# A change to a kernel

A Trainium2 kernel in Tile. Each change is traced through the code before it is run; then its result is given, and at the end why.

## The inputs

From the reference program:

~~~python
D_MODEL = 1024
BATCH = 1
SEQ = 1024
DEPTH = 2
A_HEADS = 4
A_KEY_DIM = 128
A_VAL_DIM = 128
A_KEY_WIDTH = A_HEADS * A_KEY_DIM
A_WIDTH = A_HEADS * A_VAL_DIM
HGRN_CHUNK = 64
B_WIDTH = D_MODEL - A_WIDTH
B_BLOCKS = 8
B_BLOCK_DIM = B_WIDTH // B_BLOCKS
B_CONV = 4
RG_C = 8.0
C_HEADS = 16
C_HEAD_DIM = D_MODEL // C_HEADS
Q_BLOCK = 128
D_FF = 2816
FFN_CONV = 3
EPS = 1e-6
N_EVEN = (DEPTH + 1) // 2
N_ODD = DEPTH // 2
EVEN_SIZES = (A_KEY_WIDTH, A_KEY_WIDTH, A_WIDTH, A_WIDTH, B_WIDTH, B_WIDTH)
EVEN_IN = sum(EVEN_SIZES)
ODD_SIZES = (D_MODEL, D_MODEL, D_MODEL, C_HEADS)
ODD_IN = sum(ODD_SIZES)
kernel_name = 'hybrid_hgrn2_rglru_fox_convffn'
_drawn_inputs = setup_inputs
def setup_inputs(seed: int = 0) -> dict:
    key = jax.random.key(seed)
    ks = jax.random.split(key, 20)
    f32 = jnp.float32
    nrm = jax.random.normal
    a0 = jax.random.uniform(ks[11], (N_EVEN, B_WIDTH), f32, 0.9 ** (1.0 / RG_C), 0.999 ** (1.0 / RG_C))
    return {
        'x': nrm(ks[0], (BATCH, SEQ, D_MODEL), f32),
        'norm_gains': 1.0 + 0.1 * nrm(ks[1], (DEPTH, 4, D_MODEL), f32),
        'even_w_in': nrm(ks[2], (N_EVEN, D_MODEL, EVEN_IN), f32) * D_MODEL ** -0.5,
        'hgrn_lb_logits': 0.1 * nrm(ks[3], (DEPTH + 1, A_KEY_WIDTH), f32),
        'hgrn_norm': 1.0 + 0.1 * nrm(ks[4], (N_EVEN, A_WIDTH), f32),
        'rg_conv_w': nrm(ks[5], (N_EVEN, B_CONV, B_WIDTH), f32) * B_CONV ** -0.5,
        'rg_conv_b': 0.01 * nrm(ks[6], (N_EVEN, B_WIDTH), f32),
        'rg_wa': nrm(ks[7], (N_EVEN, B_BLOCKS, B_BLOCK_DIM, B_BLOCK_DIM), f32) * B_BLOCK_DIM ** -0.5,
        'rg_ba': 0.01 * nrm(ks[8], (N_EVEN, B_WIDTH), f32),
        'rg_wx': nrm(ks[9], (N_EVEN, B_BLOCKS, B_BLOCK_DIM, B_BLOCK_DIM), f32) * B_BLOCK_DIM ** -0.5,
        'rg_bx': 0.01 * nrm(ks[10], (N_EVEN, B_WIDTH), f32),
        'rg_lambda': jnp.log(a0) - jnp.log1p(-a0),
        'even_w_out': nrm(ks[12], (N_EVEN, A_WIDTH + B_WIDTH, D_MODEL), f32) * (A_WIDTH + B_WIDTH) ** -0.5,
        'odd_w_in': nrm(ks[13], (N_ODD, D_MODEL, ODD_IN), f32) * D_MODEL ** -0.5,
        'fox_f_bias': jax.random.uniform(ks[14], (N_ODD, C_HEADS), f32, 1.0, 5.0),
        'odd_w_out': nrm(ks[15], (N_ODD, D_MODEL, D_MODEL), f32) * D_MODEL ** -0.5,
        'ffn_w_up': nrm(ks[16], (DEPTH, D_MODEL, 2 * D_FF), f32) * D_MODEL ** -0.5,
        'ffn_conv_w': nrm(ks[17], (DEPTH, FFN_CONV, 2 * D_FF), f32) * FFN_CONV ** -0.5,
        'ffn_conv_b': 0.01 * nrm(ks[18], (DEPTH, 2 * D_FF), f32),
        'ffn_w_down': nrm(ks[19], (DEPTH, D_FF, D_MODEL), f32) * D_FF ** -0.5,
    }
def setup_inputs(seed=0):
    import zlib
    import numpy as np
    out = dict(_drawn_inputs(seed))
    spreads = {}
    factors = {'hgrn_lb_logits': 8.0, 'rg_ba': 34.946, 'rg_bx': 25.755, 'ffn_conv_b': 4.76}
    for name, (base, spread) in spreads.items():
        noise = np.random.default_rng([zlib.crc32(name.encode()), seed]).standard_normal(out[name].shape)
        drawn = base * np.exp(spread * noise) if base else spread * noise
        out[name] = __import__('jax').numpy.asarray(drawn.astype(out[name].dtype))
    for name, factor in factors.items():
        out[name] = (out[name] * factor).astype(out[name].dtype)
    return out
~~~

## The kernel

This version passes the check below. Parts that the changes do not touch are left out, as marked.

~~~python
from contextlib import ExitStack
import concourse.bass as bass
import concourse.tile as tile
from concourse import mybir
from concourse.masks import make_identity
from concourse._compat import with_exitstack
F32 = mybir.dt.float32
F32R = mybir.dt.float32r
I32 = mybir.dt.int32
BF16 = mybir.dt.bfloat16
U8 = mybir.dt.uint8
AF = mybir.ActivationFunctionType
# ... lines 13 to 16 left out
P = 128
D = 1024
T = 1024
KT = D // P
HT = 512
NH = T // HT
DFF = 2816
FT = DFF // P
EPS = 1e-6
NEG = -3.0e38
NSLOT = 23
NHALF = 11
KDEL, SDEL, GDEL, YDEL = 26, 8, 14, 20
ALT = ("query",)
PASSES = ((0, 1), (2,), (3,))
@with_exitstack
def hybrid_kernel(
# ... lines 34 to 58 stand in the diff
    act, dve, pe, pool = nc.scalar, nc.vector, nc.tensor, nc.gpsimd
    const = ctx.enter_context(tc.tile_pool(name="const", bufs=1))
    dram = ctx.enter_context(tc.tile_pool(name="dram", bufs=1, space=DRAM))
    hpool = ctx.enter_context(tc.tile_pool(name="hpool", bufs=4))
# ... lines 63 to 65 left out
    wp = ctx.enter_context(tc.tile_pool(name="wp", bufs=4))
    small = ctx.enter_context(tc.tile_pool(name="small", bufs=3))
    psp = ctx.enter_context(tc.tile_pool(name="psp", bufs=2, space=PSUM))
    low = [False]
    def slot(name, shape=(P, D), dt=F32):
        return spool.tile(list(shape), dt, tag="s4", name=name)
    def half_slot(name, shape=(P, HT), dt=F32):
        return mpool.tile(list(shape), dt, tag="s2", name=name)
    def bank(name):
        return psp.tile([P, HT], F32, tag="b4", name=name, bufs=4)
    def pj():
        return psp.tile([P, HT], F32, tag="pj", name="pj")
    def tr():
        return psp.tile([P, 4, P], F32, tag="tr", name="tr")
    def scoped(name, bufs, space=None):
        kw = {} if space is None else {"space": space}
        return tc.tile_pool(name=name, bufs=bufs, reuse_waits="tile", **kw)
    x_rows = [x[0, t * P : (t + 1) * P, :] for t in range(8)]
    out_rows = [out[0, t * P : (t + 1) * P, :] for t in range(8)]
    mids = [
# ... lines 86 to 88 left out
    ident = const.tile([P, P], F32, name="ident")
    make_identity(nc, ident)
    def rsqrt(v, n, tagp):
        y = small.tile([P, n], F32, tag=f"ry{n}", name=f"ry_{tagp}")
        c = small.tile([P, n], F32, tag=f"rc{n}", name=f"rc_{tagp}")
        dve.tensor_scalar(
            out=y.bitcast(I32), in0=v.bitcast(I32), scalar1=-0.5, scalar2=float(0x5F3759DF),
            op0=ALU.mult, op1=ALU.add,
        )
        for _ in range(3):
            dve.tensor_tensor(out=c, in0=y, in1=y, op=ALU.mult)
            dve.scalar_tensor_tensor(out=c, in0=c, scalar=-0.5, in1=v, op0=ALU.mult, op1=ALU.mult)
            dve.scalar_tensor_tensor(out=y, in0=c, scalar=1.5, in1=y, op0=ALU.add, op1=ALU.mult)
        return y
# ... lines 103 to 111 left out
    def load_split(src, a, alloc=None):
        b = HT // a
        raw = rawp.tile([P, a, b], F32, tag="raw", name="raw")
        nc.sync.dma_start(out=raw, in_=src)
        if alloc is None:
            hl = wp.tile([P, 2, a, b], F32R, tag="hl", name="hl")
        else:
            hl = alloc([P, 2, a, b])
        act.copy(hl[:, 0], raw)
        (pool if low[0] else dve).tensor_tensor(out=hl[:, 1], in0=raw, in1=hl[:, 0].bitcast(F32), op=ALU.subtract)
        return hl
    def split(hi, lo, src):
        act.copy(hi, src)
        dve.tensor_tensor(out=lo, in0=src, in1=hi.bitcast(F32), op=ALU.subtract)
    def mm3(o, wh, wl, xh, xl, start, stop):
# ... lines 127 to 135 stand in the diff
            w = wt[k // 4]
            mm3(o, w[:, 0, k % 4], w[:, 1, k % 4], hh[:, k, :], hl[:, k, :], k == 0, k == KT - 1)
            yield
    def proj_cols(o, wt, h, half):
        for _ in proj_steps(o, wt, h, half):
            pass
    def new_h():
        return [
            tuple(hpool.tile([P, KT, HT], F32R, tag="hT", name=f"h{s}{i}") for s in "hl")
            for i in range(NH)
        ]
    def gain_bcast(l, i):
# ... lines 148 to 154 stand in the diff
        ss = small.tile([P, n], F32, tag=f"m{n}", name="ss")
        srcs = parts if isinstance(parts, list) else [parts]
        if len(srcs) == 2:
            dve.tensor_tensor(out=ss, in0=srcs[0], in1=srcs[1], op=ALU.add)
            dve.tensor_scalar(out=ss, in0=ss, scalar1=1.0 / D, scalar2=EPS, op0=ALU.mult, op1=ALU.add)
# ... lines 160 to 173 stand in the diff
                cs = slice(q * HT, (q + 1) * HT)
                dve.scalar_tensor_tensor(
                    out=hts[i][:, cs], in0=xts[i][:, cs], scalar=rs[:, i : i + 1], in1=g[q],
                    op0=ALU.mult, op1=ALU.mult,
                )
        return hts
    def turn_rows(ts, hts, h):
        for t, ht in zip(ts, hts):
            hh, hl = h[t // 4]
            c0 = (t % 4) * P
            for q in range(2):
                tp = tr()
                for k in range(4):
                    pe.transpose(tp[:, k, :], ht[:, (4 * q + k) * P : (4 * q + k + 1) * P], ident)
                split(hh[:, 4 * q : 4 * q + 4, c0 : c0 + P], hl[:, 4 * q : 4 * q + 4, c0 : c0 + P], tp)
    def pre_norm(ts, xts, g, h):
        turn_rows(ts, norm_rows(xts, g), h)
    def tok_proj(half, tiles, wsrc, xsrc, gpost, dst, tail, early, passes=((0, 1, 2, 3),), beside=None, part=None, kept={}):
# ... lines 192 to 204 left out
        acc = {tt: bank("dn") for tt in range(4)}
# ... lines 206 to 218 left out
        def gains(tts):
            for tt in tts:
                dve.tensor_tensor(out=y1[tt][:, HT:], in0=acc[tt], in1=gpost[1], op=ALU.mult)
        for ps in passes:
            if part:
                acc = dict(enumerate([pj(), pj()] + [tr().rearrange("p a b -> p (a b)") for _ in range(2)]))
                product(1, acc, [nk - 1])
            else:
                acc = {tt: bank("dn") for tt in ps}
# ... lines 228 to 231 left out
            for n in range(0, len(ps), 2):
                tts = ps[n : n + 2]
                xts = []
# ... lines 235 to 237 left out
                rs = moments(len(tts), [ss0[:, cols], ss1[:, cols]])
                if not early:
                    gains(tts)
                for i, tt in enumerate(tts):
                    xt = slot("xt")
# ... lines 243 to 254 left out
                tail([4 * half + tt for tt in tts], xts)
    def tail_to(hn, g):
        return lambda ts, xts: pre_norm(ts, xts, g, hn)
    def ffn(l, h, xsrc, dst, tail):
        gpost = gain_bcast(l, 3)
        cw = cws[l]
        for half in range(NH):
            acts = []
            for f in range(FT):
                low[0] = f < 4
# ... lines 265 to 271 stand in the diff
                    act.activation(
                        out=y, in_=u, func=AF.Identity, scale=cw[:, 2, c : c + 1], bias=cw[:, 3, c : c + 1]
                    )
                    for d in (1, 2):
                        wcol = cw[:, 2 - d, c : c + 1]
                        dve.scalar_tensor_tensor(
                            out=y[:, d:], in0=u[:, : HT - d], scalar=wcol, in1=y[:, d:],
                            op0=ALU.mult, op1=ALU.add,
                        )
                        if half:
                            dve.scalar_tensor_tensor(
                                out=y[:, :d], in0=halo[:, c, 2 - d :], scalar=wcol, in1=y[:, :d],
                                op0=ALU.mult, op1=ALU.add,
# ... lines 285 to 287 left out
                    conv.append(y)
                gt, vl = conv
                act.activation(out=gt, in_=gt, func=AF.Gelu_apprx_tanh)
                dve.tensor_tensor(out=gt, in0=gt, in1=vl, op=ALU.mult)
# ... lines 292 to 298 stand in the diff
            room = [hpool.tile([P, 4, 2, 1, HT], F32R, tag="hT", name="wk") for _ in range(4)]
            kept = {}
            def keep(k):
                if k < 16:
                    kept[k] = load_split(wsrc(k, 1), 1, lambda shape: room[k // 4][:, k % 4])
# ... lines 304 to 321 stand in the diff
    later = []
    def after(n, fn):
        later.append([n, fn])
    def run_later(force=False):
        for it in later:
            it[0] -= 1
        while later:
            due = [it for it in later if force or it[0] <= 0]
            if not due:
                break
            for it in due:
# ... lines 333 to 356 stand in the diff
        dve.tensor_tensor(out=mx, in0=mx, in1=lbv[:, 2], op=ALU.max)
        ex = small.tile([P, 3, 4], F32, tag="ex", name="ex", bufs=1)
        for i in range(3):
            dve.tensor_tensor(out=ex[:, i], in0=lbv[:, i], in1=mx, op=ALU.subtract)
        act.activation(out=ex, in_=ex, func=AF.Exp)
        dve.tensor_tensor(out=mx, in0=ex[:, 0], in1=ex[:, 1], op=ALU.add)
        dve.tensor_tensor(out=mx, in0=mx, in1=ex[:, 2], op=ALU.add)
        dve.reciprocal(out=mx, in_=mx)
        dve.tensor_tensor(out=mx, in0=ex[:, 0], in1=mx, op=ALU.mult)
        for i, (a, b) in enumerate(((0.5, 0.5), (-0.5, 0.5), (0.5, -0.5))):
            dve.tensor_scalar(out=fgc[:, i], in0=mx, scalar1=a, scalar2=b, op0=ALU.mult, op1=ALU.add)
        for dst, src in ((hg, vec[:, 12:16]), (rba, vec[:, 36:40]), (rbx, vec[:, 40:44])):
            dve.tensor_scalar(out=dst, in0=src, scalar1=0.5, scalar2=None, op0=ALU.mult)
    def decay_vectors():
        lam = vec[:, 44:48]
        e = small.tile([P, 4], F32, tag="se", name="se", bufs=1)
        a1 = small.tile([P, 4], F32, tag="sa", name="sa", bufs=1)
        a2 = small.tile([P, 4], F32, tag="sb", name="sb", bufs=1)
        dve.scalar_tensor_tensor(out=e, in0=lam, scalar=-1.0, in1=lam, op0=ALU.mult, op1=ALU.min)
        act.activation(out=e, in_=e, func=AF.Exp)
        log1p_into(sph, e, a1, a2)
        dve.tensor_scalar(out=a1, in0=lam, scalar1=-1.0, scalar2=0.0, op0=ALU.mult, op1=ALU.max)
# ... lines 379 to 409 stand in the diff
        pool.affine_select(
            out=mtmp, in_=mtmp, pattern=[[64, 2], [1, 64]], compare_op=ALU.is_ge, fill=0.0,
            base=0, channel_multiplier=-1,
        )
        pool.affine_select(
            out=mtmp, in_=mtmp, pattern=[[-64, 2], [0, 64]], compare_op=ALU.is_ge, fill=0.0,
            base=0, channel_multiplier=1,
        )
        for i in range(4):
            dve.tensor_copy(mask[:, i, :], mtmp.rearrange("p a b -> p (a b)"))
        for z in scz:
            pool.memset(z, 0.0)
    def hgrn_blocks(hd):
        tiles = {}
        c0, c1, n1 = (fgc[:, i, hd : hd + 1] for i in range(3))
        prev = [None]
        def both(nm):
            if nm not in tiles:
# ... lines 428 to 434 stand in the diff
                decays(slice(0, 2))
        def decays(hs_):
            fg, k1, kh, b = (both(nm)[:, hs_].rearrange("p h c -> p (h c)") for nm in ("fg", "k1", "kh", "b"))
            n = hs_.stop - hs_.start
            dve.tensor_scalar(out=kh, in0=fg, scalar1=n1, scalar2=c1, op0=ALU.mult, op1=ALU.add)
            dve.tensor_scalar(out=fg, in0=fg, scalar1=c1, scalar2=c0, op0=ALU.mult, op1=ALU.add)
            act.activation(out=fg, in_=fg, func=AF.Ln)
            for i in range(n):
                cs = slice(i * HT, (i + 1) * HT)
                dve.tensor_tensor_scan(b[:, cs], rst, fg[:, cs], 0.0, ALU.mult, ALU.add)
            act.activation(out=fg, in_=b, func=AF.Exp)
            act.activation(out=k1, in_=b, func=AF.Exp, scale=-1.0)
            dve.tensor_tensor(out=k1, in0=k1, in1=kh, op=ALU.mult)
            b3 = b.rearrange("p (n c) -> p n c", c=64)
            dve.tensor_tensor(out=b3, in0=b3[:, :, 63:64].to_broadcast([P, 8 * n, 64]), in1=b3, op=ALU.subtract)
            act.activation(out=b, in_=b, func=AF.Exp)
            dve.tensor_tensor(out=kh, in0=kh, in1=b, op=ALU.mult)
            def turn(half):
                kT = tr()
                for i in range(4):
                    pe.transpose(kT[:, i, :], both("kh")[:, half, i * P : (i + 1) * P], ident)
                act.copy(both("kt")[:, half], kT.rearrange("p a b -> p (a b)"))
# ... lines 457 to 469 stand in the diff
                    pe.transpose(t[:, i, :], vT[:, i * P : (i + 1) * P], ident)
# ... lines 471 to 477 stand in the diff
            kt, v = (t.rearrange("p (a b) -> p a b", b=P) for t in (kt, v))
            st = tr()
            for i in range(4):
                cs = slice(i * P, (i + 1) * P)
                pe.matmul(st[:, i, :], k1[:, cs], q[:, cs], start=True, stop=True)
            sc = scz[half]
            dve.copy_predicated(sc, mask, st)
            ups = [bank("u").rearrange("p (a b) -> p a b", b=P) for _ in range(2)]
            for n in range(8):
                r0 = 64 * (n % 2)
                pe.matmul(
                    ups[n % 2][:, n // 2, :], kt[r0 : r0 + 64, n // 2, :], v[r0 : r0 + 64, n // 2, :],
                    start=True, stop=True,
                )
            states = []
            for n in range(8):
                states.append(prev[0])
                if n % 4 == 0:
                    sg4 = half_slot("S", (P, 4, P))
                s = sg4[:, n % 4, :]
                u = ups[n % 2][:, n // 2, :]
                if prev[0] is None:
                    dve.tensor_copy(s, u)
                else:
                    dve.scalar_tensor_tensor(
                        out=s, in0=prev[0], scalar=fg[:, 64 * n + 63 : 64 * n + 64], in1=u,
                        op0=ALU.mult, op1=ALU.add,
                    )
                prev[0] = s
            after(8, lambda: combine(half, states))
        def combine(half, states):
            q, sg, sc = both("q")[:, half], both("sg")[:, half], scz[half]
            v = both("v")[:, half].rearrange("p (a b) -> p a b", b=P)
            om = bank("om").rearrange("p (a b) -> p a b", b=P)
            for i in range(4):
                pe.matmul(om[:, i, :], sc[:, i, :], v[:, i, :], start=True, stop=False, skip_group_check=True)
                for e2 in range(2):
# ... lines 515 to 517 left out
                    c0 = i * P + 64 * e2
# ... lines 519 to 524 left out
            ss = small.tile([P, 4], F32, tag="ss4", name="ss4")
            dve.tensor_reduce(out=ss, in_=on, axis=AX.X, op=ALU.add)
            dve.tensor_scalar(out=ss, in0=ss, scalar1=1.0 / P, scalar2=EPS, op0=ALU.mult, op1=ALU.add)
            rs = rsqrt(ss, 4, "hg")
            dve.tensor_tensor(out=on, in0=om, in1=rs.unsqueeze(2).to_broadcast([P, 4, P]), op=ALU.mult)
            def finish():
                oT = tr()
                for i in range(4):
                    pe.transpose(oT[:, i, :], on[:, i, :], ident)
                dve.scalar_tensor_tensor(
                    out=sg, in0=sg, scalar=1.0, in1=oT.rearrange("p a b -> p (a b)"), op0=ALU.add, op1=ALU.mult
                )
                m = mix[hd][half] = slot("mix", (P, 2, HT), F32R)
                g_c = hg[:, hd : hd + 1]
                act.mul(m[:, 0], sg, g_c)
                dve.scalar_tensor_tensor(
# ... lines 541 to 556 stand in the diff
                dve.scalar_tensor_tensor(
                    out=xf[:, d:], in0=o[:, : HT - d], scalar=wcol, in1=xf[:, d:], op0=ALU.mult, op1=ALU.add
                )
                if half:
                    dve.scalar_tensor_tensor(
                        out=xf[:, :d], in0=rh[:, c, 3 - d :], scalar=wcol, in1=xf[:, :d],
                        op0=ALU.mult, op1=ALU.add,
                    )
            if not half:
# ... lines 566 to 572 stand in the diff
            if not half:
                return
            ra, ix, a, w = (t.rearrange("p h c -> p (h c)") for t in (gas, gxs, xfs, ws))
            dve.scalar_tensor_tensor(out=ix, in0=ix, scalar=1.0, in1=a, op0=ALU.add, op1=ALU.mult)
            act.activation(out=a, in_=ra, func=AF.Exp, scale=spn[:, cc], bias=spn[:, cc])
            act.activation(out=ra, in_=ra, func=AF.Tanh, scale=sph[:, cc], bias=sph[:, cc])
            dve.tensor_tensor(out=w, in0=a, in1=a, op=ALU.mult)
            dve.scalar_tensor_tensor(out=w, in0=w, scalar=1.0, in1=ra, op0=ALU.add, op1=ALU.mult)
            act.activation(out=w, in_=w, func=AF.Sqrt)
# ... lines 582 to 637 stand in the diff
    tail = tail_to(h2, gain_bcast(0, 2))
# ... lines 639 to 649 stand in the diff
    zd = dram.tile([16, T], F32, tag="zd", name="zd")
    gs = {}
    def gate_setup():
# ... lines 653 to 666 stand in the diff
            base=0, channel_multiplier=-1,
        )
        pool.affine_select(
# ... lines 670 to 672 left out
        onr = gs["crs"][:, 4, :]
        pool.tensor_copy(onr, ones)
# ... lines 675 to 677 left out
    def gate_logits(half):
        wf = gs["wf"]
        o = pj()
        hh, hl = h3[half]
        for k in range(KT):
            pe.matmul(o, wf[:, k, :], hh[:, k, :], start=(k == 0), stop=False)
            pe.matmul(o, wf[:, k, :], hl[:, k, :], start=False, stop=(k == KT - 1))
        zt = half_slot("zt", (16, HT))
        act.copy(zt, o[32:48, :])
# ... lines 687 to 693 stand in the diff
        log1p_into(ls, e, s1, s2)
        dve.tensor_scalar(out=z, in0=z, scalar1=0.0, scalar2=None, op0=ALU.min)
        dve.scalar_tensor_tensor(out=ls, in0=ls, scalar=-2.0, in1=z, op0=ALU.mult, op1=ALU.add)
        dve.tensor_tensor_scan(s1, ones, ls, 0.0, ALU.mult, ALU.add)
    def gate_rows():
        s1, pfx, c, crs = gs["seg"][2], gs["seg"][6], gs["seg"][7], gs["crs"]
        off = pj()
        pe.matmul(off[:, 0:2], pfx, s1[:, P - 2 : P], start=True, stop=True)
        offs = small.tile([P, 1], F32, tag="offs", name="offs", bufs=1)
# ... lines 703 to 719 left out
        if (par, nm) not in bufs:
# ... lines 721 to 737 left out
    def evac_k(j, half, o):
        cs = slice(half * HT, (half + 1) * HT)
        k1, k2 = proj[j]["k"]
# ... lines 741 to 747 left out
    def evac_v(j, half, o):
        vT = half_slot("vT")
        act.copy(vT, o)
        vs = proj[j]["v"]
        def finish():
            t = tr() if j == 7 else pj().rearrange("p (a b) -> p a b", b=P)
            for i in range(4):
                pe.transpose(t[:, i, :], vT[:, i * P : (i + 1) * P], ident)
            kb = slice(4 * half, 4 * half + 4)
            for i in range(2):
                mine, oth = MINE[i], MINE[1 - i]
                split(vs[i][:, kb, mine], vs[i][:, kb, oth], t[:, :, mine])
            if half:
# ... lines 761 to 767 stand in the diff
        def fetch(nm):
# ... lines 769 to 775 stand in the diff
                fetch(nm)
        for nm, half in order:
            if nm not in ws:
                fetch(nm)
            o = bank("pr") if j == 0 and nm == "q" else pj()
            for _ in proj_steps(o, ws[nm], h3, half):
                run_later()
                yield
            EVAC[nm](j, half, o)
            if nm == "k" and half:
# ... lines 786 to 789 left out
        for nm, src in (("q", qa), ("k", ka)):
# ... lines 791 to 795 left out
    def attention():
        groups = [(j, i, g4) for j in range(8) for i, g4 in (GORD if j < 7 else GLAST)]
        units, pieces = [], []
        for gi, (j, i, g4) in enumerate(groups):
            first = len(units)
# ... lines 801 to 812 left out
        outs = {}
        pend = []
        def score(gi, b, c0):
            j, i, g4 = groups[gi]
            q1, q2 = (proj[j]["q"][n][i] for n in range(2))
            k1, k2 = (proj[j]["k"][n][i] for n in range(2))
            nk = (b + 1) * P
            qs = slice(b * P, nk)
            st = prs[gi].setdefault(b, {"lgs": []})
            if c0 == 0:
                st["nm"] = small.tile([P, 2], F32, tag="nm", name="nm", bufs=6)
                st["sm"] = small.tile([P, 2], F32, tag="sm", name="sm", bufs=6)
                st["p"] = slot("pl") if b >= 4 else half_slot("ps")
            nm, sm, p = st["nm"], st["sm"], st["p"]
# ... lines 827 to 866 left out
        def weigh_unit(gi, u, pt, n):
# ... lines 868 to 886 left out
            if last:
# ... lines 888 to 890 left out
                c0 = 256 * (g4 % 2)
                nc.sync.dma_start(out=od[j][g4 // 2][mine, c0 : c0 + 256], in_=ot[mine, :])
        at = 0
        for n in range(len(units) + 1):
            while at < len(pieces) and pieces[at][0] <= n:
                _, gi, b, c0 = pieces[at]
# ... lines 897 to 899 left out
            if n < len(units):
                yield groups[units[n][0]][0], "t", n
                pend.append(turn_unit(*units[n]))
            if len(pend) == 2 or n == len(units):
                yield groups[pend[0][0]][0], "w", n
                weigh_unit(*pend.pop(0))
    ms = [[None] * 8 for _ in range(NH)]
    part = []
    EARLY = 2
    def load_mix(half, j):
        m = ms[half][j] = slot("m1", (P, 2, HT), F32R)
        oj = rawp.tile([P, HT], F32, tag="raw", name="oj")
# ... lines 912 to 919 stand in the diff
        def fetch():
# ... lines 921 to 927 stand in the diff
            if k == 0:
                acc = [pj() for _ in range(2)]
            if len(ready) < len(turns):
                fetch()
            w, m = ready[n], ms[0][k]
            for i in range(2):
                ah, al = (m[:, e, (t0 + i) * P : (t0 + i + 1) * P] for e in range(2))
                mm3(acc[i], ah, al, w[:, 0, 0], w[:, 1, 0], k == 0, k == 6)
                yield
# ... lines 937 to 944 left out
        for _ in early_out():
# ... lines 946 to 950 left out
        for _ in range(n):
# ... lines 952 to 955 left out
    first = project(0, [(nm, half) for half in range(NH) for nm in "qkv"])
# ... lines 957 to 959 left out
    def tail_attention(ts, xts):
        hts = norm_rows(xts, g3)
# ... lines 962 to 974 left out
    for _ in first:
# ... lines 976 to 1001 left out
    low[0] = False
    h4 = new_h()
    gpost = gain_bcast(1, 1)
    tail = tail_to(h4, gain_bcast(1, 2))
# ... lines 1006 to 1022 stand in the diff
    import concourse.tile as _tile
    from concourse import mybir as _mybir
# ... lines 1025 to 1032 stand in the diff
        dt = _mybir.dt.from_np(_np.dtype(dtype))
        args.append(nc.dram_tensor(f"out_{i}_dram", shape, dt, kind="ExternalOutput").ap())
    with _tile.TileContext(nc) as tc:
        hybrid_kernel(tc, *args)
# ... lines 1037 to 1039 left out
~~~

## The check

Each version is built for the chip and then run in the instruction-level simulator with its race detector on. The run must end, and the outputs must be finite and agree with the reference within bounds. A version can fail by a data race, a semaphore race, a deadlock, NaN or inf, wrong values, a read of memory that it has not written, or a refusal by the build. The simulator fills memory that was never written with NaN and refuses most reads of bytes that still belong to an earlier tile. Tile gives a tile its slot at its first write; tiles of one tag take their slots in the order in which the code first writes them, while other ready work may be reordered; a deadlock over slots is found when the kernel is built.

## Change 1, to the kernel above

~~~diff
--- before.py
+++ after.py
@@ -34,25 +34,20 @@
     ctx: ExitStack,
     tc: tile.TileContext,
     x: bass.AP,
-    norm_gains: bass.AP,
-    even_w_in: bass.AP,
-    hgrn_lb_logits: bass.AP,
-    hgrn_norm: bass.AP,
-    rg_conv_w: bass.AP,
-    rg_conv_b: bass.AP,
-    rg_wa: bass.AP,
-    rg_ba: bass.AP,
-    rg_wx: bass.AP,
-    rg_bx: bass.AP,
-    rg_lambda: bass.AP,
-    even_w_out: bass.AP,
-    odd_w_in: bass.AP,
-    fox_f_bias: bass.AP,
-    odd_w_out: bass.AP,
-    ffn_w_up: bass.AP,
-    ffn_conv_w: bass.AP,
-    ffn_conv_b: bass.AP,
-    ffn_w_down: bass.AP,
+    x_cols: bass.AP,
+    gains: bass.AP,
+    vecs: bass.AP,
+    conv: bass.AP,
+    fox_bias: bass.AP,
+    w_first: bass.AP,
+    w_mix: bass.AP,
+    w_gates: bass.AP,
+    w_out0: bass.AP,
+    w_qkv: bass.AP,
+    w_forget: bass.AP,
+    w_out1: bass.AP,
+    w_up: bass.AP,
+    w_down: bass.AP,
     out: bass.AP,
 ):
     nc = tc.nc
@@ -127,9 +122,8 @@
         pe.matmul(o, wh, xh, start=start, stop=False)
         pe.matmul(o, wh, xl, start=False, stop=False)
         pe.matmul(o, wl, xh, start=False, stop=stop)
-    def load_cols(w, c0, alloc=None):
-        wr = w[:, c0 : c0 + P].rearrange("(k p) c -> p k c", p=P)
-        return [load_split(wr[:, 4 * i : 4 * i + 4, :], 4, alloc) for i in range(2)]
+    def load_cols(w, alloc=None):
+        return [load_split(w[i].rearrange("p (k c) -> p k c", k=4), 4, alloc) for i in range(2)]
     def proj_steps(o, wt, h, half):
         hh, hl = h[half]
         for k in range(KT):
@@ -148,7 +142,7 @@
         gs = []
         for n in range(2):
             g = half_slot(f"gain{l}{i}")
-            nc.gpsimd.dma_start(out=g, in_=norm_gains[l, i, n * HT : (n + 1) * HT].partition_broadcast(P))
+            nc.gpsimd.dma_start(out=g, in_=gains[l, i, n * HT : (n + 1) * HT].partition_broadcast(P))
             gs.append(g)
         return gs
     def moments(n, parts):
@@ -160,14 +154,14 @@
         else:
             dve.tensor_scalar(out=ss, in0=srcs[0], scalar1=1.0 / D, scalar2=EPS, op0=ALU.mult, op1=ALU.add)
         return rsqrt(ss, n, "m")
-    def norm_rows(xts, g, inplace=False):
+    def norm_rows(xts, g):
         n = len(xts)
         ss = small.tile([P, n], F32, tag=f"ss{n}", name="ss")
         hts = []
         for i in range(n):
-            ht = half_slot("sq", (P, D), BF16) if inplace else slot("ht")
+            ht = slot("ht")
             act.activation(out=ht, in_=xts[i], func=AF.Square, accum_out=ss[:, i : i + 1])
-            hts.append(xts[i] if inplace else ht)
+            hts.append(ht)
         rs = moments(n, ss)
         for i in range(n):
             for q in range(2):
@@ -265,7 +259,7 @@
                 conv = []
                 for s in range(2):
                     c = s * FT + f
-                    wt = load_cols(ffn_w_up[l], c * P)
+                    wt = load_cols(w_up[l, c])
                     u = pj()
                     proj_cols(u, wt, h, half)
                     y = half_slot("cv")
@@ -292,7 +286,7 @@
                 a = slot("act", (P, 2, HT), F32R)
                 split(a[:, 0], a[:, 1], gt)
                 acts.append(a)
-            wsrc = lambda k, nh: ffn_w_down[l, k * P : (k + 1) * P, nh * HT : (nh + 1) * HT].unsqueeze(1)
+            wsrc = lambda k, nh: w_down[l, k * P : (k + 1) * P, nh * HT : (nh + 1) * HT].unsqueeze(1)
             if l == 0 or half == 0:
                 tok_proj(half, acts, wsrc, xsrc, gpost, dst, tail, True)
                 continue
@@ -304,18 +298,17 @@
             tok_proj(half, acts, wsrc, xsrc, gpost, dst, tail, False, passes=PASSES, beside=keep, kept=kept)
     fgc = const.tile([P, 3, 4], F32, name="fgc")
     hvec = const.tile([P, 16], F32, name="hvec")
-    vec = const.tile([P, 48], F32, name="vec")
+    vec = const.tile([P, 56], F32, name="vec")
     sph = const.tile([P, 4], F32, name="sph")
     spn = const.tile([P, 4], F32, name="spn")
     cws = [const.tile([P, 4, 2 * FT], F32, name=f"cw{l}") for l in range(2)]
+    ones = const.tile([P, P], F32, name="ones")
     fb = const.tile([16, 1], F32, name="fb")
     halo = const.tile([P, 2 * FT, 2], F32, name="halo")
     rh = const.tile([P, 4, 3], F32, name="rh")
     mask = const.tile([P, 4, P], U8, name="mask")
-    rst = const.tile([P, HT], BF16, name="rst")
     cmask = const.tile([P, P], U8, name="cmask")
     negs = const.tile([P, P], F32, name="negs")
-    bdw = [const.tile([P, P], F32, name=f"bd{n}") for n in range(2)]
     hg, rba, rbx = (hvec[:, 4 * i : 4 * i + 4] for i in range(3))
     cvw = vec[:, 16:32].rearrange("p (r h) -> p r h", r=4)
     cvb = vec[:, 32:36]
@@ -333,24 +326,6 @@
                 later.remove(it)
                 it[1]()
     def mixer_vectors():
-        vt = half_slot("vt", (P, P))
-        pool.memset(vt, 0.0)
-        srcs = [
-            (hgrn_lb_logits.rearrange("r (h p) -> (r h) p", p=P), 12),
-            (hgrn_norm.rearrange("r (h p) -> (r h) p", p=P), 4),
-            (rg_conv_w[0].rearrange("r (h p) -> (r h) p", p=P), 16),
-            (rg_conv_b.rearrange("r (h p) -> (r h) p", p=P), 4),
-            (rg_ba.rearrange("r (h p) -> (r h) p", p=P), 4),
-            (rg_bx.rearrange("r (h p) -> (r h) p", p=P), 4),
-            (rg_lambda.rearrange("r (h p) -> (r h) p", p=P), 4),
-        ]
-        r = 0
-        for s, n in srcs:
-            nc.sync.dma_start(out=vt[r : r + n, :], in_=s)
-            r += n
-        tv = tr()[:, 0, :]
-        pe.transpose(tv, vt, ident)
-        dve.tensor_copy(vec, tv[:, :48])
         lbv = vec[:, 0:12].rearrange("p (r h) -> p r h", r=3)
         mx = small.tile([P, 4], F32, tag="mx", name="mx", bufs=1)
         dve.tensor_tensor(out=mx, in0=lbv[:, 0], in1=lbv[:, 1], op=ALU.max)
@@ -379,31 +354,9 @@
         dve.scalar_tensor_tensor(out=sph, in0=sph, scalar=2.0, in1=a1, op0=ALU.mult, op1=ALU.add)
         dve.tensor_scalar(out=sph, in0=sph, scalar1=4.0, scalar2=None, op0=ALU.mult)
         dve.tensor_scalar(out=spn, in0=sph, scalar1=-1.0, scalar2=None, op0=ALU.mult)
-    def conv_vectors():
-        for l in range(2):
-            for j in range(2):
-                ct = half_slot("ct", (P, P))
-                pool.memset(ct, 0.0)
-                for i in range(2):
-                    tap = 2 * j + i
-                    s = ffn_conv_w[l, tap] if tap < 3 else ffn_conv_b[l]
-                    nc.gpsimd.dma_start(
-                        out=ct[i * 2 * FT : (i + 1) * 2 * FT, :], in_=s.rearrange("(f p) -> f p", p=P)
-                    )
-                def turn(l=l, j=j, ct=ct):
-                    tv = tr()[:, 0, :]
-                    pe.transpose(tv, ct, ident)
-                    dve.tensor_copy(
-                        cws[l][:, 2 * j : 2 * j + 2, :], tv[:, : 4 * FT].rearrange("p (i f) -> p i f", i=2)
-                    )
-                after(16 + 4 * l + 2 * j, turn)
-        nc.gpsimd.dma_start(out=fb, in_=fox_f_bias.rearrange("o c -> c o"))
-    w_in = even_w_in[0]
     mix = [[None] * NH for _ in range(8)]
     h = new_h()
     scz = [half_slot("scz", (P, 4, P)) for _ in range(NH)]
-    for w in bdw:
-        pool.memset(w, 0.0)
     def masks():
         mtmp = half_slot("mtmp", (P, 2, 64))
         pool.memset(mtmp, 1.0)
@@ -428,7 +381,9 @@
                 tiles[nm] = slot(nm, (P, NH, HT))
             return tiles[nm]
         def forget(half, o):
-            act.activation(out=both("fg")[:, half], in_=o, func=AF.Tanh, scale=0.5)
+            fg = both("fg")[:, half]
+            scaled(fg, o, half)
+            act.activation(out=fg, in_=fg, func=AF.Tanh, scale=0.5)
             if hd == 0:
                 decays(slice(half, half + 1))
             elif half:
@@ -457,13 +412,14 @@
             for i in range(n):
                 after(KDEL + 2 * i, lambda half=hs_.start + i: turn(half))
         def query(half, o):
-            q = both("q")[:, half]
-            act.activation(out=q, in_=o, func=AF.Tanh, scale=0.5)
-            dve.scalar_tensor_tensor(out=q, in0=q, scalar=1.0, in1=o, op0=ALU.add, op1=ALU.mult)
+            q, y = both("q")[:, half], half_slot("s")
+            scaled(y, o, half)
+            act.activation(out=q, in_=y, func=AF.Tanh, scale=0.5)
+            dve.scalar_tensor_tensor(out=q, in0=q, scalar=1.0, in1=y, op0=ALU.add, op1=ALU.mult)
             dve.scalar_tensor_tensor(out=q, in0=q, scalar=0.5, in1=both("fg")[:, half], op0=ALU.mult, op1=ALU.mult)
         def value(half, o):
             vT = half_slot("s")
-            act.copy(vT, o)
+            scaled(vT, o, half)
             def turn():
                 t = tr()
                 for i in range(4):
@@ -471,7 +427,9 @@
                 act.copy(both("v")[:, half], t.rearrange("p a b -> p (a b)"))
             after(4, turn)
         def gate(half, o):
-            act.activation(out=both("sg")[:, half], in_=o, func=AF.Tanh, scale=0.5)
+            sg = both("sg")[:, half]
+            scaled(sg, o, half)
+            act.activation(out=sg, in_=sg, func=AF.Tanh, scale=0.5)
             after(SDEL, lambda: scores(half))
         def scores(half):
             fg, k1, q, kt, v = (both(nm)[:, half] for nm in ("fg", "k1", "q", "kt", "v"))
@@ -541,16 +499,17 @@
                     out=m[:, 1], in0=sg, scalar=g_c, in1=m[:, 0].bitcast(F32), op0=ALU.mult, op1=ALU.subtract
                 )
             after(10, finish)
-        return [(512, forget), (0, query), (1024, value), (1536, gate)]
+        return [(4 + hd, forget), (hd, query), (8 + hd, value), (12 + hd, gate)]
     hs = {}
     def rg_x(c):
         cc = slice(c, c + 1)
-        for w, src in zip(bdw, (rg_wa, rg_wx)):
-            for i in range(2):
-                nc.gpsimd.dma_start(out=w[64 * i : 64 * i + 64, 64 * i : 64 * i + 64], in_=src[0, 2 * c + i])
+        bdw = const.tile([P, 2, P], F32, tag="bdw", name="bdw")
+        nc.gpsimd.dma_start(out=bdw, in_=w_gates[c].rearrange("p (a b) -> p a b", a=2))
         xfs, gas, gxs, ws = (slot(n, (P, NH, HT)) for n in ("xf", "ga", "gx", "w"))
         def conv(half, o):
-            xf = xfs[:, half]
+            xf, y = xfs[:, half], half_slot("s")
+            scaled(y, o, half)
+            o = y
             act.activation(out=xf, in_=o, func=AF.Identity, scale=cvw[:, 3, cc], bias=cvb[:, cc])
             for d in (1, 2, 3):
                 wcol = cvw[:, 3 - d, cc]
@@ -566,7 +525,7 @@
                 dve.tensor_copy(rh[:, c, :], o[:, HT - 3 :])
             after(GDEL, lambda: gates(half))
         def gates(half):
-            for gts, w, bias in ((gas, bdw[0], rba), (gxs, bdw[1], rbx)):
+            for gts, w, bias in ((gas, bdw[:, 0], rba), (gxs, bdw[:, 1], rbx)):
                 gp = bank("gp")
                 pe.matmul(gp, w, xfs[:, half], start=True, stop=True)
                 act.activation(out=gts[:, half], in_=gp, func=AF.Tanh, scale=0.5, bias=bias[:, cc])
@@ -582,56 +541,109 @@
             dve.scalar_tensor_tensor(out=w, in0=w, scalar=0.5, in1=ix, op0=ALU.mult, op1=ALU.mult)
             dve.tensor_tensor_scan(ix, a, w, 0.0, ALU.mult, ALU.add)
             hs[c] = gxs
-        return [(2048, conv)]
+        return [(16 + c, conv)]
     def rg_y(c):
         def gelu(half, o):
             gy = half_slot("s")
-            act.activation(out=gy, in_=o, func=AF.Gelu_apprx_tanh)
+            scaled(gy, o, half)
+            act.activation(out=gy, in_=gy, func=AF.Gelu_apprx_tanh)
             def finish():
                 dve.tensor_tensor(out=gy, in0=gy, in1=hs[c][:, half], op=ALU.mult)
                 m = mix[4 + c][half] = slot("mix", (P, 2, HT), F32R)
                 split(m[:, 0], m[:, 1], gy)
             after(YDEL, finish)
-        return [(2560, gelu)]
+        return [(20 + c, gelu)]
     def block(evac, halves, wt, new=pj):
         for half in halves:
             o = new()
             for _ in proj_steps(o, wt, h, half):
                 run_later()
             evac(half, o)
-    g = gain_bcast(0, 0)
+    rb = slot("rb", (P, NH, HT))
+    def scaled(y, o, half):
+        dve.tensor_tensor(out=y, in0=o, in1=rb[:, half], op=ALU.mult)
+    def load_x(half, k, acc):
+        xr = half_slot("xr")
+        nc.sync.dma_start(out=xr, in_=x_cols[k * P : (k + 1) * P, half * HT : (half + 1) * HT])
+        hh, hl = h[half]
+        g = vec[:, 48 + k : 49 + k]
+        act.mul(hh[:, k, :], xr, g)
+        dve.scalar_tensor_tensor(
+            out=hl[:, k, :], in0=xr, scalar=g, in1=hh[:, k, :].bitcast(F32), op0=ALU.mult, op1=ALU.subtract
+        )
+        if k == 0:
+            act.activation(out=acc, in_=xr, func=AF.Square)
+            return
+        act.activation(out=xr, in_=xr, func=AF.Square)
+        pool.tensor_tensor(out=acc, in0=acc, in1=xr, op=ALU.add)
+    def root_squares(half, acc):
+        st = tr()
+        for t in range(4):
+            pe.matmul(st[:, t, 0:2], acc[:, t * P : (t + 1) * P], ones[:, 0:2], start=True, stop=True)
+        ss = small.tile([P, 4], F32, tag="rx", name="rx")
+        dve.tensor_scalar(out=ss, in0=st[:, :, 0], scalar1=1.0 / D, scalar2=EPS, op0=ALU.mult, op1=ALU.add)
+        rs = rsqrt(ss, 4, "x")
+        for t in range(4):
+            dve.tensor_scalar(
+                out=acc[:, t * P : (t + 1) * P], in0=ident, scalar1=rs[:, t : t + 1], scalar2=None, op0=ALU.mult
+            )
+        def spread():
+            o = tr().rearrange("p a b -> p (a b)")
+            pe.matmul(o, ones, acc, start=True, stop=True)
+            act.copy(rb[:, half], o)
+        return spread
+    nc.scalar.dma_start(out=vec, in_=vecs)
+    pool.memset(ones, 1.0)
+    rst = half_slot("rst", (P, HT), BF16)
     pool.memset(rst, 1.0)
     pool.memset(rst.rearrange("p (n c) -> p n c", c=64)[:, :, 0:1], 0.0)
-    xts = []
-    for t in range(8):
-        xt = slot("xt")
-        nc.sync.dma_start(out=xt, in_=x_rows[t])
-        xts.append(xt)
     order = [(hgrn_blocks, 1), (hgrn_blocks, 2), (hgrn_blocks, 3)]
     order += [(fn, c) for c in range(4) for fn in (rg_x, rg_y)]
     with tc.manual_schedule(engines={nc.tensor.engine}):
-        ts = lambda n: range(2 * n, 2 * n + 2)
-        rows = lambda n: norm_rows(xts[2 * n : 2 * n + 2], g, True)
-        for n in ((0,), (1,), (2, 3)):
-            turn_rows(n, norm_rows(xts[n[0] : n[-1] + 1], g, True), h)
-        rest = [rows(n) for n in (2, 3)]
+        accs = [half_slot("acc") for _ in range(NH)]
+        ws = []
+        for k in range(KT):
+            ws.append(load_split(w_first[k].rearrange("p (b c) -> p b c", b=4), 4, lambda s: slot("w0", s, F32R)))
+            load_x(0, k, accs[0])
+        blocks = hgrn_blocks(0)
+        def first(n, half, o):
+            hh, hl = h[half]
+            for k in range(KT):
+                w = ws[k]
+                mm3(o, w[:, 0, n], w[:, 1, n], hh[:, k, :], hl[:, k, :], k == 0, k == KT - 1)
+                yield
+        outs = [bank("py") for _ in blocks]
+        steps = [first(n, 0, o) for n, o in enumerate(outs)]
+        for k in range(KT):
+            for st in steps:
+                next(st)
+        for k in range(KT):
+            load_x(1, k, accs[1])
+        spread = root_squares(0, accs[0])
+        for st in steps:
+            next(st, None)
+        spread()
         mixer_vectors()
-        blocks = hgrn_blocks(0)
-        low[0] = True
-        ws = [load_cols(w_in, col, None if n < 2 else lambda s: slot("w0", s, F32R)) for n, (col, _) in enumerate(blocks)]
-        low[0] = False
         masks()
-        for half in range(NH):
-            for n, (col, evac) in enumerate(blocks):
-                block(evac, [half], ws[n], (lambda: bank("py")) if evac.__name__ in ALT else pj)
-                if half == 0 and n in (2, 3):
-                    turn_rows(ts(n), rest[n - 2], h)
+        for (_, evac), o in zip(blocks, outs):
+            evac(0, o)
+        for n, (_, evac) in enumerate(blocks):
+            o = bank("py") if evac.__name__ in ALT else pj()
+            for k, _ in enumerate(first(n, 1, o)):
+                run_later()
+                if n == 0 and k == 3:
+                    spread = root_squares(1, accs[1])
+            if n == 0:
+                spread()
+            evac(1, o)
         for fn, i in order:
             if fn is hgrn_blocks and i == 1:
-                conv_vectors()
+                for l in range(2):
+                    nc.gpsimd.dma_start(out=cws[l], in_=conv[l].rearrange("p (j f) -> p j f", j=4))
+                nc.gpsimd.dma_start(out=fb, in_=fox_bias)
                 decay_vectors()
             for col, evac in fn(i):
-                block(evac, range(NH), load_cols(w_in, col + i * P), (lambda: bank("py")) if fn is rg_y or evac.__name__ in ALT else pj)
+                block(evac, range(NH), load_cols(w_mix[col]), (lambda: bank("py")) if fn is rg_y or evac.__name__ in ALT else pj)
         run_later(True)
     h2 = new_h()
     gpost = gain_bcast(0, 1)
@@ -639,11 +651,10 @@
     for half in range(NH):
         tok_proj(
             half, [mix[k][half] for k in range(8)],
-            lambda k, nh: even_w_out[0, k * P : (k + 1) * P, nh * HT : (nh + 1) * HT].unsqueeze(1),
+            lambda k, nh: w_out0[k * P : (k + 1) * P, nh * HT : (nh + 1) * HT].unsqueeze(1),
             x_rows, gpost, mids[0], tail, half == 0,
         )
     h3 = new_h()
-    w_in1 = odd_w_in[0]
     od = [[dram.tile([P, HT], F32, tag=f"od{j}_{i}", name=f"od{j}_{i}") for i in range(NH)] for j in range(8)]
     qa = dram.tile([16, 4, T], F32, tag="qa", name="qa")
     ka = dram.tile([16, 4, T], F32, tag="ka", name="ka")
@@ -653,14 +664,13 @@
         segs = slot("segs", (P, 8, P))
         gs["seg"] = [segs[:, i, :] for i in range(8)]
         gs["crs"] = slot("crs", (P, 5, P), F32R)
-        ones, pfx = gs["seg"][5], gs["seg"][6]
+        pfx = gs["seg"][6]
         prefix = pfx.rearrange("p (a b) -> p a b", b=8)
         wf = gs["wf"] = slot("wf", (P, KT, P), F32R)
         wr = rawp.tile([P, KT, 16], F32, tag="raw", name="wfr")
-        nc.sync.dma_start(out=wr, in_=w_in1[:, 3072:3088].rearrange("(k p) c -> p k c", p=P))
+        nc.sync.dma_start(out=wr, in_=w_forget.rearrange("p (k c) -> p k c", k=KT))
         pool.memset(wf.bitcast(F32), 0.0)
         split(wf[:, :, 0:16], wf[:, :, 32:48], wr)
-        pool.memset(ones, 1.0)
         pool.memset(prefix, 1.0)
         pool.affine_select(
             out=prefix, in_=prefix, pattern=[[8, 16], [1, 8]], compare_op=ALU.is_gt, fill=0.0,
@@ -687,7 +697,7 @@
         dve.scalar_tensor_tensor(out=zt, in0=o[0:16, :], scalar=fb, in1=zt, op0=ALU.add, op1=ALU.add)
         nc.sync.dma_start(out=zd[:, half * HT : (half + 1) * HT], in_=zt)
     def gate_sums():
-        z, e, s1, s2, ls, ones = gs["seg"][:6]
+        z, e, s1, s2, ls = gs["seg"][:5]
         nc.sync.dma_start(out=z, in_=zd.rearrange("h (s c) -> (h s) c", c=P))
         dve.scalar_tensor_tensor(out=e, in0=z, scalar=-1.0, in1=z, op0=ALU.mult, op1=ALU.min)
         act.activation(out=e, in_=e, func=AF.Exp)
@@ -761,7 +771,7 @@
                 proj[j]["ready"] = True
         after(4, finish)
     EVAC = {"q": evac_q, "k": evac_k, "v": evac_v}
-    COL = {"q": 0, "k": D, "v": 2 * D}
+    COL = {"q": 0, "k": 8, "v": 16}
     def project(j, order):
         pr = proj[j] = {"ready": False, "scores": False}
         ws = {}
@@ -769,7 +779,7 @@
             alloc = None
             if j == 0 and nm == "v":
                 alloc = lambda shape: slot("w0", shape, F32R)
-            ws[nm] = load_cols(w_in1, COL[nm] + j * P, alloc)
+            ws[nm] = load_cols(w_qkv[COL[nm] + j], alloc)
             pr[nm] = qkv_slots(j % 2, nm)
         if j == 0:
             for nm in "qkv":
@@ -912,8 +922,8 @@
         nc.sync.dma_start(out=oj, in_=od[j][half])
         act.copy(m[:, 0], oj)
         pool.tensor_tensor(out=m[:, 1], in0=oj, in1=m[:, 0].bitcast(F32), op=ALU.subtract)
-    def w_out1(k, nh):
-        return odd_w_out[0, k * P : (k + 1) * P, nh * HT : (nh + 1) * HT].unsqueeze(1)
+    def out1(k, nh):
+        return w_out1[k * P : (k + 1) * P, nh * HT : (nh + 1) * HT].unsqueeze(1)
     def early_out():
         turns = [(t0, k) for t0 in (0, 2) for k in range(7)]
         ready = []
@@ -921,7 +931,7 @@
             t0, k = turns[len(ready)]
             if t0 == 0:
                 load_mix(0, k)
-            ready.append(load_split(w_out1(k, 1), 1))
+            ready.append(load_split(out1(k, 1), 1))
         for _ in range(EARLY):
             fetch()
         for n, (t0, k) in enumerate(turns):
@@ -1006,17 +1016,53 @@
     load_mix(0, 7)
     for half in range(NH):
         tok_proj(
-            half, ms[half], w_out1, mids[1], gpost, mids[2], tail, half == 0,
+            half, ms[half], out1, mids[1], gpost, mids[2], tail, half == 0,
             beside=(lambda k: load_mix(1, k)) if half == 0 else None,
             part=part if half == 0 else None,
         )
     ffn(1, h4, mids[2], out_rows, lambda ts, xts: None)
 _INS = [
-    "x", "norm_gains", "even_w_in", "hgrn_lb_logits", "hgrn_norm", "rg_conv_w", "rg_conv_b", "rg_wa", "rg_ba",
-    "rg_wx", "rg_bx", "rg_lambda", "even_w_out", "odd_w_in", "fox_f_bias", "odd_w_out", "ffn_w_up",
-    "ffn_conv_w", "ffn_conv_b", "ffn_w_down",
+    "x", "x_cols", "gains", "vecs", "conv", "fox_bias", "w_first", "w_mix", "w_gates", "w_out0", "w_qkv",
+    "w_forget", "w_out1", "w_up", "w_down",
 ]
 _OUTS = [((1, 1024, 1024), "float32")]
+def _layout(inputs):
+    import numpy as np
+    a = {k: np.asarray(v) for k, v in inputs.items()}
+    x = a["x"]
+    w0, w1, up = a["even_w_in"][0], a["odd_w_in"][0], a["ffn_w_up"]
+    def blocks(w):
+        lead, n = w.shape[:-2], w.shape[-1]
+        w = w.reshape(*lead, 2, 4, P, n // P, P)
+        d = len(lead)
+        return w.transpose(*range(d), d + 3, d, d + 2, d + 1, d + 4).reshape(*lead, n // P, 2, P, 4 * P)
+    rows = [
+        a["hgrn_lb_logits"], a["hgrn_norm"], a["rg_conv_w"][0], a["rg_conv_b"], a["rg_ba"], a["rg_bx"],
+        a["rg_lambda"], a["norm_gains"][0, 0],
+    ]
+    gates = np.zeros((4, P, 2, P), x.dtype)
+    for n, w in enumerate((a["rg_wa"][0], a["rg_wx"][0])):
+        for i in range(8):
+            r = slice(64 * (i % 2), 64 * (i % 2) + 64)
+            gates[i // 2, r, n, r] = w[i]
+    conv = np.concatenate([a["ffn_conv_w"], a["ffn_conv_b"][:, None]], 1)
+    return {
+        "x": x,
+        "x_cols": x[0].T,
+        "gains": a["norm_gains"],
+        "vecs": np.concatenate([r.reshape(-1, P) for r in rows]).T,
+        "conv": conv.reshape(2, 4, 2 * FT, P).transpose(0, 3, 1, 2).reshape(2, P, 8 * FT),
+        "fox_bias": a["fox_f_bias"].T,
+        "w_first": w0.reshape(KT, P, 6, 4, P)[:, :, :4, 0][:, :, [1, 0, 2, 3]].reshape(KT, P, 4 * P),
+        "w_mix": blocks(w0),
+        "w_gates": gates.reshape(4, P, 2 * P),
+        "w_out0": a["even_w_out"][0],
+        "w_qkv": blocks(w1[:, : 3 * D]),
+        "w_forget": w1[:, 3 * D :].reshape(KT, P, 16).transpose(1, 0, 2).reshape(P, KT * 16),
+        "w_out1": a["odd_w_out"][0],
+        "w_up": blocks(up),
+        "w_down": a["ffn_w_down"],
+    }
 def kernel(**inputs):
     import numpy as _np
     import concourse.bacc as _bacc
@@ -1025,8 +1071,9 @@
     from concourse.bass_utils import run_bass_kernel_spmd as _run
     nc = _bacc.Bacc("TRN2", target_bir_lowering=False, num_devices=1)
     arrays, args = {}, []
+    laid = _layout(inputs)
     for name in _INS:
-        a = _np.ascontiguousarray(inputs[name])
+        a = _np.ascontiguousarray(laid[name])
         arrays[f"in_{name}_dram"] = a
         args.append(nc.dram_tensor(f"in_{name}_dram", a.shape, _mybir.dt.from_np(a.dtype), kind="ExternalInput").ap())
     for i, (shape, dtype) in enumerate(_OUTS):
~~~

### Trace

**Step 1. The hunks, in order.**
- Signature: new input names, such as `x_cols`, `vecs`, `w_first`, `w_mix`.
- `load_cols(w, alloc)`: reads a pre-blocked `[2, P, 512]` array; tag `hl` or the given allocator.
- `gain_bcast`: reads `gains`. `norm_rows` loses `inplace`.
- `ffn`: `w_up[l, c]` and `w_down`.
- Const tiles: `vec` 48 to 56 columns, `ones` added; `rst` and the two `bdw` tiles leave.
- `mixer_vectors` drops its DMAs and transpose; `conv_vectors` goes.
- The HGRN evacuations `forget`, `query`, `value`, `gate` and RG `conv`, `gelu` first call `scaled(y, o, half)`, which reads the `s4` tile `rb`.
- `rg_x`: one `bdw` tile `[P, 2, P]` per `c`, tag `bdw`, one buffer.
- New `load_x`, `root_squares`; `rst` becomes an `s2` half slot.
- The schedule of head 0 is rewritten: four `py` banks accumulate half 0 together, then all four evacuations run in a row.
- Fox gate: `ones` comes from const; `wr` from `w_forget`.
- `COL`, `w_qkv`, `out1`, `_INS`, `_layout`, `kernel`: layout and names.

**Step 2. Do the host layouts give the right blocks?** `w0.reshape(KT, P, 6, 4, P)[:, :, :4, 0]` takes head 0 of sections q, f, v, g, and `[1, 0, 2, 3]` orders them f, q, v, g. The returned list is `forget, query, value, gate`, so `ws[k][:, 0, n]` matches. `blocks` turns rows `(2, 4, P)` into `[n/P, 2, P, 4*P]`. `load_cols` splits the last dim into `(k c)` with k=4, so `wt[k // 4][:, 0, k % 4]` is K-tile k. Indices 4+hd, hd, 8+hd, 12+hd, 16+c and 20+c are the old columns divided by 128. `vecs` has 12+4+16+4+4+4+4+8 = 56 rows; `vec[:, 48 + k]` is norm gain k. These agree.

**Step 3. Is the deferred normalisation right?** `load_x` sets h to x times gain, with no row scale. `root_squares` sums squares over partitions with `acc` as stationary and `ones[:, 0:2]` as moving, giving tokens on partitions. `rs` then scales `ident` into a diagonal in `acc`, and `ones` times that diagonal puts rs of each token on every partition: `rb[:, half]`. `scaled` multiplies the product by it. The four matmuls into `st` each have `start=True` at different columns of one bank. The Trainium skill's PSUM page says the flag clears only bits, not data, so these single matmuls keep their results. The maths closes.

**Step 4. Banks and slots.** `outs` takes all four `b4` banks, one accumulation group each, so no group clears another's bits. `root_squares` and `spread` use `tr`. The next `b4` user is written after `evac(0, outs[0])` reads bank 0. In `s4`, at the start of head 0: eight `w0`, `rb`, and up to eight HGRN tiles make 17 of 23. In `s2`: `rst`, two `acc`, two `scz`, `mtmp`, rotating `xr` and `s`, against 11. `xr` is released by its own square and add. Const changes by +32, +512, −1024, and `bdw` at 1024 bytes replaces two of 512: smaller. No shortage shows.

**Step 5. `bdw` with one buffer.** Is tile c still needed when tile c+1 is loaded? `gates(1)` is due 14 calls after `conv(1)`, and `rg_y(c)` makes 16 calls before `rg_x(c+1)`. The last reader of tile c is therefore traced earlier.

**Step 6. Delays of head 0, old order.** `run_later` subtracts one per call. The old code ran a block of eight calls for each of forget, query, value and gate, half 0. Counting from `forget(0)` as call 0, `query(0)` came at 8, `value(0)` at 16, `gate(0)` at 24. `decays(slice(0, 1))` queued `after(KDEL + 2 * i, ...)` with `KDEL` 26, so `turn(0)`, the writer of `kt`, ran at call 26. `gate` queued `after(SDEL, lambda: scores(half))` with `SDEL` 8, so `scores(0)` ran at 24 + 8 = 32. `kt` came first by six calls.

**Step 7. Delays of head 0, new order.** The code is now

`for (_, evac), o in zip(blocks, outs): evac(0, o)`

with no `run_later` between the four. All of them fall at call 0. `later` then holds `turn(0)` for `kt` at 26, the `value` turn at 4, and `scores(0)` at 8.

The loop `for k, _ in enumerate(first(n, 1, o)): run_later()` makes eight calls for n=0:
- call 1: counts 25, 3, 7;
- call 4: the `value` turn runs and writes `v[:, 0]`;
- call 8 (k=7): `scores(0)` has count 0 and runs, while the `kt` turn has 18 left.

**Step 8. What does `scores(0)` read?** It takes `fg, k1, q, kt, v`. `fg` and `k1` were written by `decays(0:1)`, `q` by `query(0)`, `v` at call 4. For `kt`, is there another writer? The only one is `act.copy(both("kt")[:, half], ...)` inside `turn(half)`. It runs at call 26, which falls in n=3 (calls 25 to 32). `both("kt")` in `scores` therefore creates the tile, with no write before it. The first reading instruction is `pe.matmul(ups[n % 2][:, n // 2, :], kt[r0 : r0 + 64, n // 2, :], ...)`.

**Step 9. Could something bring `turn(0)` forward?** `run_later` forces only with `force=True`, and in this stretch the call has no argument; the forced call stands after all blocks. The `decays` queue lines are unchanged and `KDEL` stays 26. Dependencies follow the order in which the code issues accesses, so the later copy is ordered after the matmul as an overwrite and cannot feed it. TensorE is also under `manual_schedule`. Nothing closes this.

**Step 10. Half 1.** `forget(1)` falls at call 8, `turn(1)` at 34, `gate(1)` at 32, `scores(1)` at 40. That half is in order. For later heads, forget for half 1 is at 16, and with gate's half-0 evacuation at 56 the turns at 42 and 44 precede `scores`. Only half 0 of head 0 is wrong.

**Step 11. Forecast.** The premature read of `kt` is certain on every schedule, since program order itself puts the reader at call 8 and the only writer at call 26. The bytes are never written for that tile. The expected report is a read of unwritten memory or of another tile's bytes. A builder that cannot place a tile read before its first write might report a deadlock or refusal instead, but the cause is the same. Nothing else traced fails earlier.

Verdict before the run: it reads memory that it has not written, or goes out of bounds (chance of passing: 4 in 100).

### Result

The version read memory that it had not written, or went out of bounds.

~~~text
RuntimeError: Attempt to read data for sbuf tensor kt_510 (id: 81) accessed memory that's uninitialized
~~~

## Trying a fix

Steps 7 and 8 found this fault: tile `kt_510` is the `kt` that `scores(0)` of head 0 reads at call 8, before `turn(0)` at call 26. The repair must put that copy ahead of the matmuls; shortening this one delay leaves every other queued piece in place.

~~~diff
--- before.py
+++ after.py
@@ -411,5 +411,5 @@
                 act.copy(both("kt")[:, half], kT.rearrange("p a b -> p (a b)"))
             for i in range(n):
-                after(KDEL + 2 * i, lambda half=hs_.start + i: turn(half))
+                after((SDEL - 2 if hs_.stop == 1 else KDEL) + 2 * i, lambda half=hs_.start + i: turn(half))
         def query(half, o):
             q, y = both("q")[:, half], half_slot("s")
~~~

Only head 0, half 0 calls `decays` with a stop of 1, so only its `turn` moves, to call 6, two calls before `scores(0)`. Half 1 keeps 34 against 40. The turn takes one of two `tr` banks between `root_squares(1)` and `scores(0)`; each bank is emptied by work that needs no later matmul, so no cycle appears. The main risk is a value fault that the early stop hid. Chance of passing: 82 in 100.

The patched version passed the check.

The run confirms that the earlier turn cures the fault under the build and the simulator; the patched version was not run on a chip. It gives up calls between the forget evacuation and the transposes, 6 where there were 26, and the copy now leads `scores(0)` by two calls, not six. Delaying that half's `scores` in `gate` to a call after 26, but before `scores(1)` at 40 because `prev` carries the state from half 0 to half 1, would be another place to mend. The result also shows that the early stop hid no other fault that the check finds.

## Why change 1 failed

The rule is the code's own: `later` counts `run_later()` calls, so the deferred writer of `kt` must come due before its deferred reader. In the passing kernel nothing but the eight calls that `block` made before each evacuation kept that order; `SDEL` is shorter than `KDEL`.

A chip would be harmed too (not run): program order itself puts the matmuls first, so they would multiply whatever bytes lay there and corrupt the states.

The trace in hindsight. One clause is too strong: step 11 says the bytes "are never written for that tile", but `turn(0)` writes them at call 26, so they are only not yet written at the read. Steps 6 to 8 decided the case and hold. Step 10 also holds: 34 before 40 for half 1, and 42 and 44 before 64 and 72 for later heads. The first result settles step 11's alternative of a build refusal or deadlock: the kernel was built and the simulator refused the read. Step 4's slot capacities rest on pool lines left out and on `NSLOT` and `NHALF`; the failing version was built and reached the simulator, and the patched version was built and passed, so no shortage stopped either. Step 4's list for `s2` also leaves out the `S` tiles, two for each call of `scores`, that `sg4 = half_slot("S", (P, 4, P))` takes.

To carry over. When a change regroups calls around work deferred by a call count, recount from the new starting points when each deferred writer and its deferred reader come due, for each half and for the first head separately.
